# A change to a kernel

A Trainium2 kernel in Tile for eight cores. Each change is traced through the code before it is run; then its result is given, and at the end why.

## The inputs

From the reference program:

~~~python
D_MODEL = 1024
BATCH = 1
SEQ = 512
DEPTH = 2
HEAD_DIM = 64
ROT_DIM = HEAD_DIM // 4
ROPE_THETA = 500000.0
BLOCK = 128
RMS_EPS = 1e-6
LN_EPS = 1e-5
A_HEADS = (D_MODEL // 2) // HEAD_DIM
A_KV_HEADS = 2
A_WINDOW = 128
CONV_CH = D_MODEL // 2
CONV_WIDTH = 31
C_HEADS = (D_MODEL // 2) // HEAD_DIM
DILATED_PAIRS = ((128, 1), (512, 4), (2048, 16))
D_CH = D_MODEL // 2
D_GROUPS = D_CH // HEAD_DIM
CHUNK = 128
D_FF = ((8 * D_MODEL // 3 + 255) // 256) * 256
A_Q = A_HEADS * HEAD_DIM
A_KV = A_KV_HEADS * HEAD_DIM
EVEN_IN = A_Q + 2 * A_KV + 2 * CONV_CH
EVEN_OUT = A_Q + CONV_CH
C_W = C_HEADS * HEAD_DIM
ODD_IN = 3 * C_W + 2 * D_CH
ODD_OUT = C_W + D_CH
N_EVEN = (DEPTH + 1) // 2
N_ODD = DEPTH // 2
kernel_name = 'hybrid_swa_sink_conformer_dilated_gmlp'
_first_inputs = setup_float32
_narrow_inputs = setup_float32
~~~

The reference program's inputs, by name, type and shape, before any split over the cores:

~~~text
x: bfloat16 [1, 512, 1024]
ev_norm_g: bfloat16 [1, 1024]
ev_w_in: bfloat16 [1, 1024, 1792]
ev_sinks: bfloat16 [1, 8]
ev_conv_w: bfloat16 [1, 31, 512]
ev_conv_b: bfloat16 [1, 512]
ev_conv_ln_g: bfloat16 [1, 512]
ev_conv_ln_b: bfloat16 [1, 512]
ev_w_out: bfloat16 [1, 1024, 1024]
od_norm_g: bfloat16 [1, 1024]
od_w_in: bfloat16 [1, 1024, 2560]
od_sgu_ln_g: bfloat16 [1, 512]
od_sgu_ln_b: bfloat16 [1, 512]
od_spatial_w: bfloat16 [1, 8, 128, 128]
od_spatial_b: bfloat16 [1, 8, 128]
od_w_out: bfloat16 [1, 1024, 1024]
ffn_norm_g: bfloat16 [2, 1024]
ffn_w_gate: bfloat16 [2, 1024, 2816]
ffn_w_up: bfloat16 [2, 1024, 2816]
ffn_w_down: bfloat16 [2, 2816, 1024]
final_norm_g: bfloat16 [1024]
~~~

## The kernel

This version passes the check below. Parts that the changes do not touch are left out, as marked.

~~~python
import ml_dtypes
import numpy as np
import concourse.bass as bass
import concourse.tile as tile
from concourse import mybir
BF = mybir.dt.bfloat16
FH = mybir.dt.float16
F32 = mybir.dt.float32
ACT = mybir.ActivationFunctionType
ALU = mybir.AluOpType
AX = mybir.AxisListType
ET = mybir.EngineType
# ... lines 13 to 20 left out
def _consts():
    ident = np.eye(128, dtype=np.float32)
# ... lines 23 to 35 left out
    hi = lg.astype(ml_dtypes.bfloat16).astype(np.float64)
# ... lines 37 to 52 left out
class Planner:
# ... lines 54 to 62 left out
    def add(self, prio, gen):
        at = self.cur["end"] if self.cur else (0.0, "L")
        self.streams.append({"prio": prio, "gen": gen, "end": at, "req": None})
    def put(self, name):
        self.tok[name] = self.cur["end"]
# ... lines 68 to 71 left out
    def give(self, b):
        self.banks[b] = self.cur["end"][0]
# ... lines 74 to 91 left out
    def run(self, idle):
        while self.streams:
# ... lines 94 to 117 left out
            _, st, start = best
# ... lines 119 to 138 left out
def kernel(tc: tile.TileContext, ins: dict, outs: list) -> None:
# ... lines 140 to 146 left out
    V, S, G, T, D = nc.vector, nc.scalar, nc.gpsimd, nc.tensor, nc.sync
# ... lines 148 to 153 left out
    ):
        P = Planner(7)
        put = P.put
        held = {}
        def bank(dt=F32):
            i = P.take()
            t_ = pp.tile([128, 512 if dt == F32 else 1024], dt, name=f"bank{i}", tag=f"bank{i}")
            held[id(t_)] = (t_, i)
            return t_
        def give(t_):
            P.give(held.pop(id(t_))[1])
# ... lines 165 to 176 left out
        S.dma_start(out=idt[:], in_=id_d[:, :])
        ident, half2, perm = idt[:, 0:128], idt[:, 128:192], idt[:, 192:320]
        S.preload_act_table_set("exp_and_others")
        prm0 = wp.tile([8, 128], BF, name="prm0")
        S.dma_start(out=prm0[:], in_=ins["ev_norm_g"][0, :].rearrange("(t p) -> t p", p=128))
        xt = ap.tile([128, 4, 1024], BF, name="xt", tag="big0")
# ... lines 183 to 185 left out
        wev = wp.tile([128, 8, 320], BF, name="wev")
# ... lines 187 to 211 left out
        def bcast64(name, src, off=0):
# ... lines 213 to 223 left out
        def load_ffn(i):
            wg = wp.tile([128, 8, 352], BF, name=f"wg{i}")
            wu = wp.tile([128, 8, 352], BF, name=f"wu{i}")
            wd = wp.tile([128, 3, 1024], BF, name=f"wd{i}")
            for j in range(4):
                rs = slice(j * 256, (j + 1) * 256)
# ... lines 230 to 240 left out
        for i, src in enumerate((ins["ffn_norm_g"][0, :], ins["ffn_norm_g"][1, :], ins["od_norm_g"][0, :], ins["final_norm_g"][:])):
            load(False, out=prm[i * 8:(i + 1) * 8, :], in_=src.rearrange("(t p) -> t p", p=128))
        ffn_w = [load_ffn(0)]
        wod = wp.tile([128, 8, 320], BF, name="wod")
        odw = ins["od_w_in"]
        for dst, off in [(0, 0), (64, 512), (192, 1024), (256, 2048), (128, 1536)]:
            load(out=wod[:, :, dst:dst + 64],
                        in_=odw[0, :, bass.ds(pid * 64 + off, 64)].rearrange("(t p) c -> p t c", p=128))
        clt = wp.tile([128, 1152], BF, name="clt")
        load(out=clt[:], in_=cl_d[:, :])
        mo_hi, mo_lo, triu = clt[:, 0:512], clt[:, 512:1024], clt[:, 1024:1152]
        ws = wp.tile([128, 128], BF, name="ws")
        load(False, out=ws[:], in_=ins["od_spatial_w"][0, bass.ds(pid, 1), :, :].rearrange("o t s -> (o t) s"))
        sb0 = wp.tile([1, 128], BF, name="sb0")
        load(False, out=sb0[:], in_=ins["od_spatial_b"][0, bass.ds(pid, 1), :])
        sgr = wp.tile([2, 2, 64], BF, name="sgr")
        G.memset(sgr[:], 0.0)
        load(False, out=sgr[0:1, 1, :], in_=ins["od_sgu_ln_g"][0:1, bass.ds(pid * 64, 64)])
        sbv = wp.tile([1, 64], BF, name="sbv")
# ... lines 260 to 262 left out
        zb = wp.tile([128, 256], BF, name="zb")
        V.memset(zb[:], 0.0)
        def idle(gap):
            t = P.free_at["T"]
            n = int((gap - 0.6) / 0.213) if t < 0.1 else int((gap - 0.1) * (0.9 / 0.213 if t < 8.6 else 0.55 / 0.13))
            if gap > 0.3:
                for _ in range(min(n, 24)):
                    T.matmul(warm_ps[:, 0:256], lhsT=zb[:, 0:128], rhs=zb[:], start=True, stop=True)
        ident_h = wp.tile([128, 128], FH, name="ident_h")
        V.tensor_copy(ident_h[:], ident)
        ident_2 = wp.tile([128, 128], BF, name="ident_2")
        V.tensor_scalar(ident_2[:], ident, 0.5, None, ALU.mult)
        nhalf = wp.tile([128, 4], F32, name="nhalf")
        G.memset(nhalf[:], -0.5)
        cpk = ap.tile([128, 544], FH, name="cpk")
        G.memset(cpk[:, 0:32], 0.0)
        G.memset(cpk[:, 540:544], 0.0)
        G.memset(cpk[64:128, 285:286], 0.0)
        ones_f = wp.tile([128, 128], F32, name="ones_f")
        G.memset(ones_f[:], 1.0)
        mean_c = wp.tile([128, 1], BF, name="mean_c")
        G.memset(mean_c[:], 1.0 / 1024)
        one_r = wp.tile([128, 64], BF, name="one_r")
# ... lines 286 to 296 stand in the diff
            def gather(dst, src, pat, a2a=False):
                sem = next(sems)
                kw = {"rearrange" if a2a else "repeat": pat}
                n = cc.remote_dma_broadcast_einops(dst, src, remote_sem=sem, **kw)
                cc.wait_inc(sem, n, acquire=[dst])
            for name, t in (("c", 3.1), ("x0", 2.85), ("x1", 3.9), ("cw", 6.2), ("wglu", 6.1), ("x2", 7.5), ("wq", 8.95), ("x3", 9.7),
                            ("rot", 10.5), ("wv", 11.2), ("mask", 11.4), ("convb", 11.6), ("wo0", 18.9), ("xo", 19.0), ("ffn0", 24.5),
                            ("wd0", 27.0), ("odd", 30.6), ("olate", 32.0), ("wo1", 40.2), ("ffn1", 46.2), ("wd1", 49.2)):
                P.load(name, t)
            def cut(s):
                return slice(s * 256, (s + 1) * 256)
            hi = slice(64, 128)
# ... lines 309 to 317 stand in the diff
            vE = ap.tile([128, 4, 64], FH, name="vE")
            catE = ap.tile([128, 512], FH, name="catE")
            wsT = ap.tile([128, 128], BF, name="wsT")
            kc = ap.tile([128, 128], F32, name="kc")
            scol = ap.tile([128, 1], F32, name="scol")
            qkO = ap.tile([64, 2, 512], FH, name="qkO", tag="qkE")
            vO = ap.tile([128, 4, 64], FH, name="vO")
            catO = ap.tile([128, 512], BF, name="catO")
            hres = [None, None]
            def mine(s, name, shape, dt, tag=None):
                return ap.tile(shape, dt, name=f"{name}{s}", tag=f"{tag or name}{s}")
            def setup():
                yield "T", 0.1, ["c"], 1
                b = bank(BF)
# ... lines 332 to 337 stand in the diff
                yield "V", 0.08
                V.tensor_copy(wcol[:, 0:16], b[:, 8:24])
                yield "G", 1.85
                G.tensor_tensor(wdiag[:], half2.unsqueeze(1).to_broadcast([128, 16, 64]),
                                wcol[:, 0:16].unsqueeze(2).to_broadcast([128, 16, 64]), ALU.mult)
                put("wdiag")
                yield "V", 0.08
# ... lines 345 to 355 stand in the diff
                    yield "S", 1.04, [f"x{t}"]
                    S.activation(junk[:], xt[:, t, :], ACT.Square, scale=1.0 / 32, accum_out=ss[:, t:t + 1])
                else:
                    yield "V", 1.14, [f"x{t}"]
                    V.scalar_tensor_tensor(junk[:], xt[:, t, :], 1.0 / 1024, xt[:, t, :], ALU.mult, ALU.mult, accum_out=ss[:, t:t + 1])
                yield "G", 0.68
# ... lines 362 to 386 stand in the diff
            def proj(ps, lhs, s, half):
                for dt in range(4 * half, 4 * half + 4):
                    T.matmul(ps, lhsT=lhs(dt), rhs=xT[:, 2 * s:2 * s + 2, dt, :], start=dt == 0, stop=dt == 7)
            def pow_small(rg, v, eps):
                yield "G", 0.15 + 0.34 + 0.16 * 2
                G.tensor_scalar(rg, v, eps, None, ALU.add)
                G.tensor_tensor(rg, rg, nhalf[:, 0:2], ALU.pow)
            def bn_send(i, s, src):
                st = mine(s, "st", [128, 2, 6], F32)
                yield "V", 0.27
                for e in range(2):
                    V.bn_stats(st[:, e, :], src[:, e, :])
                yield "X", 0.14
                gather(r_st[i][s][:], st[:].rearrange("p a b -> p (a b)"), "R p f -> S p R f")
            def ln_norm(rst, src, s, eps):
                mv = mine(s, "mv", [128, 2, 2], F32)
                yield "V", 0.24
                for e in range(2):
                    V.bn_aggr(mv[:, e, :], rst[:, :, e * 6:(e + 1) * 6])
                rg = mine(s, "rg", [128, 2], F32)
                yield from pow_small(rg[:], mv[:, :, 1], eps)
                n_ = mine(s, "lnn", [128, 2, 64], FH)
                yield "V", 0.3
                for e in range(2):
                    V.tensor_scalar(n_[:, e, :], src[:, e, :], mv[:, e, 0:1], rg[:, e:e + 1], ALU.subtract, ALU.mult)
# ... lines 412 to 429 stand in the diff
                for e in range(2):
                    yield "T", 0.47, [f"cpk{s}", "wdiag"] + (["cpk0"] if s else []), int(e == 0)
                    if e == 0:
                        ps = bank()
                    t = 2 * s + e
                    for p in range(16):
                        T.matmul(ps[:, e * 64:(e + 1) * 64], lhsT=cpk[:, t * 128 + 2 * p:t * 128 + 2 * p + 128], rhs=wdiag[:, p, :],
                                 start=p == 0, stop=p == 15)
                put(f"conv{s}")
                cv = mine(s, "cv", [128, 2, 64], F32)
                yield "V", 0.2
                V.tensor_tensor(cv[:], ps[:, 0:128].rearrange("p (a b) -> p a b", a=2),
                                convb[:].unsqueeze(1).to_broadcast([128, 2, 64]), ALU.add)
                give(ps)
                yield from bn_send(0, s, cv)
                n_ = yield from ln_norm(r_st[0][s], cv, s, 1e-5)
                yield "T", 0.15, None, 1
                b = bank(FH)
                for e in range(2):
                    T.transpose(b[hi, e * 128:(e + 1) * 128], n_[:, e, :], ident_h[:])
                put(f"lt{s}")
                z = mine(s, "z", [128, 256], F32)
                t_ = mine(s, "sg", [128, 256], F32)
                yield "S", 0.57, [f"lt{s}", "wcol"]
                S.activation(t_[hi, :], b[hi, 0:256], ACT.Tanh, scale=wcol[hi, 16:17], bias=wcol[hi, 17:18])
                S.activation(z[hi, :], b[hi, 0:256], ACT.Identity, scale=wcol[hi, 16:17], bias=wcol[hi, 17:18])
                give(b)
                yield "V", 0.34
                V.scalar_tensor_tensor(catE[hi, cut(s)], t_[hi, :], 1.0, z[hi, :], ALU.add, ALU.mult)
                put(f"catc{s}")
            def rotary(raw, qk, s, nm):
                tt = mine(s, "tt", [128, 2, 256], FH)
                yield "V", 0.34
                V.tensor_tensor(tt[:], rot[:, :, cut(s)], raw[:].unsqueeze(1).to_broadcast([128, 2, 256]), ALU.mult)
                yield "T", 0.45, None, 1
                b = bank()
                for w in range(2):
                    c = slice(w * 64, w * 64 + 64)
                    T.matmul(b[0:64, cut(w)], lhsT=ident_h[:, c], rhs=tt[:, 0, :], start=True, stop=False)
                    T.matmul(b[0:64, cut(w)], lhsT=perm[:, c], rhs=tt[:, 1, :], start=False, stop=True)
                put(f"rt{nm}{s}")
                yield "S", 0.27
                S.copy(qk[:, 0, cut(s)], b[0:64, 0:256])
                put(f"q{nm}{s}")
                yield "V", 0.34, [f"rt{nm}{s}"]
                V.tensor_copy(qk[:, 1, cut(s)], b[0:64, 256:512])
                give(b)
                put(f"k{nm}{s}")
            def softmax(b, lo, n, hi_, p_, nm):
                m_ = ap.tile([128, 1], F32, name=f"m_{nm}", tag=f"m_{nm}")
                l_ = ap.tile([128, 1], F32, name=f"l_{nm}", tag=f"l_{nm}")
                yield "V", 0.07 + (hi_ - lo) * 0.00104
                V.tensor_reduce(m_[:], b[:, lo:hi_], axis=AX.X, op=ALU.max, negate=True)
                yield "S", 0.24 + (hi_ - lo) * 0.00083
                S.activation(p_[:, lo:hi_], b[:, lo:hi_], ACT.Exp, bias=m_[:], accum_out=l_[:])
                give(b)
                yield "V", 0.2 + (n - lo) * 0.0003
                V.reciprocal(l_[:], l_[:])
                V.tensor_scalar(p_[:, lo:n], p_[:, lo:n], l_[:], None, ALU.mult)
            def blk_e(blk):
# ... lines 490 to 492 left out
                b = bank()
                T.matmul(b[:, lo:257], lhsT=ident, rhs=mask_e[:, lo:257], start=True, stop=True)
                T.matmul(b[:, lo:256], lhsT=qkE[:, 0, blk * 128:(blk + 1) * 128],
                         rhs=qkE[:, 1, blk * 128 - 128 + lo:(blk + 1) * 128], start=False, stop=True, skip_group_check=True)
                p_ = mine(blk, "prob", [128, 512], FH)
                yield from softmax(b, lo, 256, 257, p_, f"{blk}")
                yield "T", 0.15, None, 1
                b = bank(FH)
                for h in range(2):
                    if blk or h:
                        T.transpose(b[:, h * 128:(h + 1) * 128], p_[:, h * 128:(h + 1) * 128], ident_h[:])
                pT = mine(blk, "pT", [128, 512], FH)
                if e:
                    yield "S", 0.27
                    S.copy(pT[:, lo:256], b[:, lo:256])
                else:
                    yield "V", 0.2
                    V.tensor_copy(pT[:, lo:256], b[:, lo:256])
                give(b)
                yield "T", 0.15, ["-", f"ve{s}", "ve0"], 1
                ps = bank()
                if blk > 0:
                    T.matmul(ps[0:64, 0:128], lhsT=vE[:, blk - 1, :], rhs=pT[:, 0:128], start=True, stop=False)
                T.matmul(ps[0:64, 0:128], lhsT=vE[:, blk, :], rhs=pT[:, 128:256], start=blk == 0, stop=True)
                yield "S", 0.2
                S.copy(catE[0:64, blk * 128:(blk + 1) * 128], ps[0:64, 0:128])
                give(ps)
# ... lines 520 to 544 stand in the diff
                yield "T", 0.3, ["xo"], 1
                b = bank(BF)
                for dt in range(8):
                    T.transpose(b[:, dt * 64:(dt + 1) * 64], xo[:, dt * 128:(dt + 1) * 128], ident[0:64, 0:64])
                T.transpose(b[:, 512:544], prm[:], ident[0:32, 0:32])
                b4 = b[:, 0:512].rearrange("p (t s k) -> p s t k", t=8, s=2)
                for s in range(2):
                    yield "S", 0.27
                    h0 = mine(s, "h0", [128, 8, 32], F32, tag="hrTrue")
                    S.copy(h0[:], b4[:, s])
                    hres[s] = h0
                yield "V", 0.1
                V.tensor_copy(gcol[:, 8:40], b[:, 512:544])
                give(b)
                put("own")
            def out_rows(wo, src, dep, s, nm):
                for dt in range(8):
                    yield "T", 0.17, ["-", dep] if dt == 0 else None, int(dt == 0)
                    if dt == 0:
                        ps = bank()
                    c = dt * 32
                    for r in range(8):
                        T.matmul(ps[:, c:c + 32], lhsT=wo[:, r, dt * 128:(dt + 1) * 128],
                                 rhs=src[:, r, :], start=r == 0, stop=r == 7)
# ... lines 569 to 618 stand in the diff
                ps = []
                for j in range(2):
                    for ft in range(3):
                        for o in range(2):
                            for dt in range(4 * j, 4 * j + 4):
                                if dt % 2 == 0:
                                    yield "T", 0.22, [f"xn{s}_{nm}_{j}", f"ffn{i}"], int(dt == 0 and o == 0), 10 + 2 * i + s
                                if dt == 0 and o == 0:
                                    ps.append(bank())
                                T.matmul(ps[ft][0:M[ft], cut(o)], lhsT=w[o][:, dt, ft * 128:ft * 128 + M[ft]], rhs=xr[:, dt, :, :],
# ... lines 629 to 653 stand in the diff
                        for ft in range(3):
                            m = M[ft]
                            T.matmul(pd[:, cut(e)], lhsT=w[2][0:m, ft, dt * 128:(dt + 1) * 128], rhs=h[0:m, ft, :], start=ft == 0, stop=ft == 2)
                    put(f"pd{i}{s}{d2}")
                    P.add(s, evac(i, s, d2, pd, part))
                for j in range(4):
                    yield "T", 0.23, [f"pt{i}{s}{j}"], int(j == 0)
                    if j == 0:
                        sm = bank()
                    for r in range(8):
                        T.matmul(sm[:, j * 64:(j + 1) * 64], lhsT=ident_2[:], rhs=r_pt[i][s][j][:, r, :], start=r == 0, stop=r == 7)
                    put(f"pc{s}_{'24'[i]}_{j}")
                return sm
            def evac(i, s, d2, pd, part):
                src = pd[:].rearrange("p (e s k) -> p s e k", e=2, s=8)
                dst = part[:, d2]
                if d2 % 2 == 0:
                    yield "V", 0.6, [f"pd{i}{s}{d2}"]
                    V.tensor_copy(dst, src)
                else:
                    yield "S", 0.48, [f"pd{i}{s}{d2}"]
                    S.copy(dst, src)
                give(pd)
# ... lines 677 to 682 stand in the diff
                T.transpose(b[:, 0:128], ws[:], ident)
                T.transpose(b[:, 128:130], sgr[:].rearrange("p a b -> p (a b)"), ident[0:2, 0:2])
                yield "V", 0.14
                V.tensor_tensor(wsT[:], b[:, 0:128], triu, ALU.mult)
                yield "V", 0.07
                V.tensor_scalar(scol[:], b[:, 128:129], 0.5, None, ALU.mult)
                give(b)
                yield "T", 0.1, None, 1
                b = bank()
                T.matmul(b[0:1, 0:128], lhsT=one_r[:, 0:1], rhs=wsT[:], start=True, stop=True)
# ... lines 693 to 699 left out
                T.matmul(b[hi, 128:256], lhsT=sbf[:], rhs=wr[:], start=True, stop=True)
                T.matmul(b[hi, 256:384], lhsT=one_r[0:1, :], rhs=sb0[:], start=True, stop=True)
                yield "V", 0.2
                V.tensor_scalar(kc[hi, :], b[hi, 128:256], 0.5, None, ALU.mult)
                yield "V", 0.2
                V.scalar_tensor_tensor(kc[hi, :], b[hi, 256:384], 0.5, kc[hi, :], ALU.mult, ALU.add)
                give(b)
                put("oset")
            def gelu2(dst, x, q_, n, shp):
                yield "S", 0.1 + n * 0.00083
                S.activation(q_, x, ACT.Square)
                yield "V", 0.07 + n * 0.0005
                V.tensor_scalar(q_, q_, 0.044715, 1.0, ALU.mult, ALU.add)
                yield "V", 0.07 + n * 0.00104
                V.tensor_tensor(q_, q_, x, ALU.mult)
                yield "S", 0.1 + n * 0.00083
                S.activation(q_, q_, ACT.Tanh, scale=0.7978845608028654)
                yield "V", 0.07 + n * 0.00104
                V.scalar_tensor_tensor(dst, q_, 1.0, x, ALU.add, ALU.mult)
            def vg_o(s):
                xr = r_xn[1][s]
                for j in range(2):
                    yield "T", 0.45, [f"xn{s}_2_{j}", "odd"], 1 if j == 0 else 0
                    if j == 0:
                        pv = bank()
                    for dt in range(4 * j, 4 * j + 4):
                        for e in range(2):
                            T.matmul(pv[:, e * 128:(e + 1) * 128], lhsT=xr[:, dt, 4 * e:4 * e + 4, :].rearrange("p a b -> p (a b)"), rhs=wod[:, dt, 192:320],
                                     start=dt == 0 and e == 0, stop=dt == 7, skip_group_check=True)
# ... lines 729 to 738 stand in the diff
                pm = bank()
                for e in range(2):
                    T.matmul(pm[hi, e * 128:(e + 1) * 128], lhsT=n_[:, e, :], rhs=wsT[:], start=True, stop=True)
                z = mine(s, "zm", [128, 2, 128], F32, tag="z")
                yield "V", 0.34
                V.scalar_tensor_tensor(z[hi], pm[hi, 0:256].rearrange("p (a b) -> p a b", a=2), scol[hi, :],
                                       kc[hi, :].unsqueeze(1).to_broadcast([64, 2, 128]), ALU.mult, ALU.add)
                give(pm)
# ... lines 747 to 755 stand in the diff
            def u_o(s):
                xr = r_xn[1][s]
                for dt in range(8):
                    if dt % 4 == 0:
                        yield "T", 0.44, [f"xn{s}_2_1", "odd"], int(dt == 0)
                    if dt == 0:
                        pu = bank()
# ... lines 763 to 771 stand in the diff
                for j in range(2):
                    yield "T", 0.45, [f"xn{s}_2_{j}", "odd"], 1 if j == 0 else 0
                    if j == 0:
                        pq = bank()
# ... lines 776 to 783 stand in the diff
                s, e = i // 2, i % 2
                n = (i + 1) * 128
                yield "T", 3 * n / 2400, [f"qo{s}", f"ko{s}", "ko0"], 1
                b = bank()
                T.matmul(b[:, 0:n], lhsT=ident, rhs=mo_hi[:, 512 - n:512], start=True, stop=False)
                T.matmul(b[:, 0:n], lhsT=ident, rhs=mo_lo[:, 512 - n:512], start=False, stop=True)
                T.matmul(b[:, 0:n], lhsT=qkO[:, 0, i * 128:(i + 1) * 128], rhs=qkO[:, 1, 0:n], start=False, stop=True, skip_group_check=True)
                p_ = mine(i, "prob", [128, 512], FH)
                yield from softmax(b, 0, n, n, p_, f"{i}")
                yield "T", 0.06 * (i + 1), None, 1
                tb = bank(FH)
                for j in range(i + 1):
                    T.transpose(tb[:, j * 128:(j + 1) * 128], p_[:, j * 128:(j + 1) * 128], ident_h[:])
                pT = mine(i, "pT", [128, 512], FH)
                if e:
                    yield "S", 0.06 + n * 0.00083
                    S.copy(pT[:, 0:n], tb[:, 0:n])
                else:
                    yield "V", 0.07 + n * 0.00055
                    V.tensor_copy(pT[:, 0:n], tb[:, 0:n])
                give(tb)
                yield "T", 0.06 * (i + 1), ["-", f"vo{s}", "vo0"], 1
                po = bank()
                for j in range(i + 1):
                    T.matmul(po[0:64, 0:128], lhsT=vO[:, j, :], rhs=pT[:, j * 128:(j + 1) * 128], start=j == 0, stop=j == i)
                yield "S", 0.2
                S.copy(catO[0:64, i * 128:(i + 1) * 128], po[0:64, 0:128])
                give(po)
                put(f"catp{i}")
            def main(s):
# ... lines 814 to 823 stand in the diff
                P.add(s, blk_o(2 * s))
                P.add(s, blk_o(2 * s + 1))
# ... lines 826 to 856 stand in the diff
                P.add(2 + s, v_e(s))
                P.add(s, blk_e(2 * s))
                P.add(s, blk_e(2 * s + 1))
            P.add(3, own_rows())
            P.add(6, odd_setup())
            for s in range(2):
                P.add(s, main(s))
            P.run(idle)
        for s in range(2):
            for g_ in range(4):
                q_ = S if s and g_ % 2 else D
                q_.dma_start(out=out[0, s * 256:(s + 1) * 256, g_ * 256:(g_ + 1) * 256].rearrange("(r p) d -> p r d", p=32),
                             in_=r_y[s][g_ * 32:(g_ + 1) * 32])
~~~

## The check

Each version is built for the chip and then run in the instruction-level simulator with its race detector on. The run must end, and the outputs must be finite and agree with the reference within bounds. A version can fail by a data race, a semaphore race, a deadlock, NaN or inf, wrong values, a read of memory that it has not written, or a refusal by the build. The simulator fills memory that was never written with NaN and refuses most reads of bytes that still belong to an earlier tile. Tile gives a tile its slot at its first write; tiles of one tag take their slots in the order in which the code first writes them, while other ready work may be reordered; a deadlock over slots is found when the kernel is built.

## Change 1, to the kernel above

~~~diff
--- before.py
+++ after.py
@@ -286,11 +286,12 @@
         G.memset(one_r[:], 1.0)
         r_st = [[ap.tile([128, 8, 12], F32, name=f"r_st{i}_{s}") for s in range(2)] for i in range(2)]
         r_cat = [[ap.tile([128, 8, 32], (FH, BF)[i], name=f"r_cat{i}_{s}") for s in range(2)] for i in range(2)]
-        r_xn = [[ap.tile([128, 8, 8, 32], FH, name=f"r_xn{i}_{s}") for s in range(2)] for i in range(3)]
+        r_xn = [[ap.tile([128, 8, 8, 32], BF, name=f"r_xn{i}_{s}") for s in range(2)] for i in range(3)]
         r_pt = [[[ap.tile([128, 8, 64], BF, name=f"r_pt{i}_{s}_{j}") for j in range(4)] for s in range(2)] for i in range(2)]
+        r_rb = [[ap.tile([128, 8, 32], F32, name=f"r_rb{i}_{s}") for s in range(2)] for i in range(3)]
         r_y = [ap.tile([128, 8, 256], BF, name=f"r_y{s}") for s in range(2)]
         shared = []
-        for grp in (*r_st, *r_cat, *r_xn, *r_pt[0], *r_pt[1], r_y):
+        for grp in (*r_st, *r_cat, *r_xn, *r_rb, *r_pt[0], *r_pt[1], r_y):
             shared += [t_[:] for t_ in grp]
         with tc.collective(replica_groups=[list(range(8))], sems=56, shared_outs=shared) as cc:
             sems = iter(list(cc.sems))
@@ -309,9 +310,9 @@
             ss = ap.tile([128, 4], F32, name="ss")
             rstd0 = ap.tile([128, 4], F32, name="rstd0")
             gcol = wp.tile([128, 40], BF, name="gcol")
-            xT = ap.tile([128, 4, 8, 128], FH, name="xT", tag="big1")
-            wgl = ap.tile([128, 8, 128], FH, name="wgl")
-            wqv = ap.tile([128, 8, 192], FH, name="wqv")
+            xT = ap.tile([128, 4, 8, 128], BF, name="xT", tag="big1")
+            rb0 = ap.tile([128, 512], F32, name="rb0")
+            gcf = wp.tile([128, 8], F32, name="gcf")
             wcol = ap.tile([128, 18], F32, name="wcol")
             wdiag = ap.tile([128, 16, 64], BF, name="wdiag")
             qkE = ap.tile([64, 2, 512], FH, name="qkE")
@@ -332,6 +333,7 @@
                 T.transpose(b[:, 0:8], prm0[:], ident[0:8, 0:8])
                 yield "V", 0.08
                 V.tensor_copy(gcol[:, 0:8], b[:, 0:8])
+                V.tensor_copy(gcf[:], b[:, 0:8])
                 put("g0")
                 yield "T", 0.1, ["cw"]
                 T.transpose(b[:, 8:26], cwr[:].rearrange("p a b -> p (a b)"), ident[0:18, 0:18])
@@ -345,11 +347,6 @@
                 V.tensor_scalar(wcol[:, 16:18], b[:, 24:26], 0.5, None, ALU.mult)
                 give(b)
                 put("wcol")
-            def fold(dst, src, dep, name, e):
-                n = src.shape[2]
-                yield e, 0.07 + n * 8 * (0.00104 if e == "V" else 0.00175), [dep, "g0"]
-                (V if e == "V" else G).tensor_tensor(dst, src, gcol[:, 0:8].unsqueeze(2).to_broadcast([128, 8, n]), ALU.mult)
-                put(name)
             def sumsq(t):
                 junk = mine(t % 2, "junk", [128, 1024], BF, tag="hff")
                 if t % 2 == 0:
@@ -362,25 +359,29 @@
                 G.tensor_scalar(rstd0[:, t:t + 1], ss[:, t:t + 1], 1e-6, None, ALU.add)
                 G.tensor_tensor(rstd0[:, t:t + 1], rstd0[:, t:t + 1], nhalf[:, 0:1], ALU.pow)
                 put(f"rs{t}")
+                dg = mine(t, "rdg", [128, 128], F32)
+                yield "V", 0.14
+                V.tensor_scalar(dg[:], ident, rstd0[:, t:t + 1], None, ALU.mult)
+                yield "T", 0.25, None, 1
+                b = bank()
+                T.matmul(b[:, 0:128], lhsT=ones_f[:], rhs=dg[:], start=True, stop=True)
+                yield "S", 0.2
+                S.copy(rb0[:, t * 128:(t + 1) * 128], b[:, 0:128])
+                give(b)
+                put(f"rb{t}")
             def flip(t):
-                xs = mine(t % 2, "xs", [128, 1024], FH)
-                if t % 2:
-                    yield "S", 0.95, [f"rs{t}"]
-                    S.activation(xs[:], xt[:, t, :], ACT.Copy, scale=rstd0[:, t:t + 1])
-                else:
-                    yield "V", 0.4, [f"rs{t}"]
-                    V.tensor_scalar(xs[:], xt[:, t, :], rstd0[:, t:t + 1], None, ALU.mult)
-                yield "T", 0.45, None, 1
-                b = bank(FH)
+                yield "T", 0.45, [f"x{t}", "c"], 1
+                b = bank(BF)
                 for dt in range(8):
-                    T.transpose(b[:, dt * 128:(dt + 1) * 128], xs[:, dt * 128:(dt + 1) * 128], ident_h[:])
+                    T.transpose(b[:, dt * 128:(dt + 1) * 128], xt[:, t, dt * 128:(dt + 1) * 128], ident)
                 put(f"f{t}")
                 b3 = b[:].rearrange("p (a b) -> p a b", a=8)
-                yield "S", 0.37, [f"f{t}"]
-                S.copy(xT[:, t, 5:8, :], b3[:, 5:8, :])
+                yield "S", 0.78, [f"f{t}", "g0"]
+                for dt in range(5, 8):
+                    S.activation(xT[:, t, dt, :], b3[:, dt, :], ACT.Copy, scale=gcf[:, dt:dt + 1])
                 put(f"xTb{t}")
-                yield "V", 0.4, [f"f{t}"]
-                V.tensor_copy(xT[:, t, 0:5, :], b3[:, 0:5, :])
+                yield "V", 0.73, [f"f{t}", "g0"]
+                V.tensor_tensor(xT[:, t, 0:5, :], b3[:, 0:5, :], gcol[:, 0:5].unsqueeze(2).to_broadcast([128, 5, 128]), ALU.mult)
                 put(f"xT{t}")
                 yield "V", 0.0, [f"xT{t}", f"xTb{t}"]
                 give(b)
@@ -412,18 +413,21 @@
                 return n_
             def conv_e(s):
                 for half in range(2):
-                    yield "T", 0.43, [f"xT{2 * s}", f"xT{2 * s + 1}", f"xTb{2 * s}", f"xTb{2 * s + 1}", "wgl"], int(half == 0)
+                    yield "T", 0.43, [f"xT{2 * s}", f"xT{2 * s + 1}", f"xTb{2 * s}", f"xTb{2 * s + 1}", "wglu"], int(half == 0)
                     if half == 0:
                         ps = bank()
-                    proj(ps[:, 0:256], lambda dt: wgl[:, dt, :], s, half)
+                    proj(ps[:, 0:256], lambda dt: wev[:, dt, 128:256], s, half)
                 put(f"gl{s}")
+                zc = mine(s, "zc", [128, 256], F32, tag="gs")
+                yield "V", 0.34, ["-", f"rb{2 * s}", f"rb{2 * s + 1}"]
+                V.tensor_tensor(zc[:], ps[:, 0:256], rb0[:, cut(s)], ALU.mult)
+                give(ps)
                 th = mine(s, "th", [64, 256], F32, tag="z")
-                yield "S", 0.31
-                S.activation(th[:], ps[hi, 0:256], ACT.Tanh, scale=0.5)
+                yield "S", 0.26
+                S.activation(th[:], zc[hi, :], ACT.Tanh, scale=0.5)
                 o = 30 + s * 256
                 yield "V", 0.34
-                V.scalar_tensor_tensor(cpk[0:64, o:o + 256], th[:], 1.0, ps[0:64, 0:256], ALU.add, ALU.mult)
-                give(ps)
+                V.scalar_tensor_tensor(cpk[0:64, o:o + 256], th[:], 1.0, zc[0:64, :], ALU.add, ALU.mult)
                 yield "G", 0.34
                 G.tensor_copy(cpk[hi, o - 1:o + 255], cpk[0:64, o:o + 256])
                 put(f"cpk{s}")
@@ -520,25 +524,26 @@
                 put(f"cata{blk}")
             def qk_e(s):
                 for half in range(2):
-                    yield "T", 0.43, [f"xT{2 * s}", f"xT{2 * s + 1}", f"xTb{2 * s}", f"xTb{2 * s + 1}", "wqk"], int(half == 0)
+                    yield "T", 0.43, [f"xT{2 * s}", f"xT{2 * s + 1}", f"xTb{2 * s}", f"xTb{2 * s + 1}", "wq"], int(half == 0)
                     if half == 0:
                         ps = bank()
-                    proj(ps[:, 0:256], lambda dt: wqv[:, dt, 0:128], s, half)
+                    proj(ps[:, 0:256], lambda dt: wev[:, dt, 0:128], s, half)
                 put(f"qkp{s}")
                 raw = mine(s, "raw", [128, 256], FH)
-                yield "S", 0.27, [f"qkp{s}"]
-                S.copy(raw[:], ps[:, 0:256])
+                yield "V", 0.34, [f"qkp{s}", f"rb{2 * s}", f"rb{2 * s + 1}"]
+                V.tensor_tensor(raw[:], ps[:, 0:256], rb0[:, cut(s)], ALU.mult)
                 give(ps)
                 yield "V", 0.0, ["-", "rot"]
                 yield from rotary(raw, qkE, s, "e")
             def v_e(s):
-                yield "T", 0.45, [f"xT{2 * s}", f"xT{2 * s + 1}", f"xTb{2 * s}", f"xTb{2 * s + 1}", "wvf"], 1
+                yield "T", 0.45, [f"xT{2 * s}", f"xT{2 * s + 1}", f"xTb{2 * s}", f"xTb{2 * s + 1}", "wv"], 1
                 ps = bank()
                 for e in range(2):
                     for dt in range(8):
-                        T.matmul(ps[:, e * 64:(e + 1) * 64], lhsT=xT[:, 2 * s + e, dt, :], rhs=wqv[:, dt, 128:192], start=dt == 0, stop=dt == 7)
-                yield "S", 0.17
-                S.copy(vE[:, 2 * s:2 * s + 2, :], ps[:, 0:128].rearrange("p (a b) -> p a b", a=2))
+                        T.matmul(ps[:, e * 64:(e + 1) * 64], lhsT=xT[:, 2 * s + e, dt, :], rhs=wev[:, dt, 256:320], start=dt == 0, stop=dt == 7)
+                yield "S", 0.3, ["-", f"rs{2 * s}", f"rs{2 * s + 1}"]
+                for e in range(2):
+                    S.activation(vE[:, 2 * s + e, :], ps[:, e * 64:(e + 1) * 64], ACT.Copy, scale=rstd0[:, 2 * s + e:2 * s + e + 1])
                 give(ps)
                 put(f"ve{s}")
             def own_rows():
@@ -569,50 +574,90 @@
                     if dt % 2:
                         put(f"pc{s}_{nm}_{dt // 2}")
                 return ps
-            def finish_rows(s, ps, gi, nm, dt_=FH, sink=None):
+            def add_rows(s, ps, gi, nm):
                 h = hres[s]
                 h2 = mine(s, f"h{nm}", [128, 8, 32], F32, tag="hr" + str(nm in "24"))
-                hg = mine(s, "hg", [128, 8, 32], F32)
+                hg = mine(s, "hg", [128, 8, 32], BF)
                 sq_ = mine(s, "sqn", [128, 8, 32], BF)
+                hres[s] = h2
                 for j in range(2):
                     d4 = slice(4 * j, 4 * j + 4)
-                    yield "V", 0.2, [f"pc{s}_{nm}_{2 * j + 1}"]
+                    yield "V", 0.2, [f"pc{s}_{nm}_{2 * j + 1}", "own"]
                     V.tensor_tensor(h2[:, d4, :], h[:, d4, :], ps[:, j * 128:(j + 1) * 128].rearrange("p (a b) -> p a b", a=4), ALU.add)
                     put(f"h2{s}_{nm}_{j}")
+                    P.add(s, hg_part(s, j, h2, hg, gi, nm))
                     yield "S", 0.2
                     S.activation(sq_[:, d4, :], h2[:, d4, :], ACT.Square)
                     put(f"sq{s}_{nm}_{j}")
-                    yield "G", 0.36, [f"h2{s}_{nm}_{j}", "own"]
-                    G.tensor_tensor(hg[:, d4, :], h2[:, d4, :], gcol[:, gi * 8 + 4 * j:gi * 8 + 4 * j + 4].unsqueeze(2).to_broadcast([128, 4, 32]), ALU.mult)
-                    put(f"hg{s}_{nm}_{j}")
-                hres[s] = h2
+                return hg, sq_
+            def hg_part(s, j, h2, hg, gi, nm):
+                d4 = slice(4 * j, 4 * j + 4)
+                yield ("V", 0.2) if j else ("G", 0.36)
+                (V if j else G).tensor_tensor(hg[:, d4, :], h2[:, d4, :],
+                                              gcol[:, gi * 8 + 4 * j:gi * 8 + 4 * j + 4].unsqueeze(2).to_broadcast([128, 4, 32]), ALU.mult)
+                put(f"hg{s}_{nm}_{j}")
+                if nm != "4":
+                    yield "X", 0.73
+                    gather(r_xn[int(nm) - 1][s][:, d4, :, :], hg[:, d4, :], "R p t k -> S p t R k")
+                    put(f"xn{s}_{nm}_{j}")
+            def finish_rows(s, ps, gi, nm):
+                hg, sq_ = yield from add_rows(s, ps, gi, nm)
                 ms = ps[:, 256:512]
                 for j in range(2):
-                    yield "T", 0.11, [f"sq{s}_{nm}_{j}"]
+                    yield "T", 0.08, [f"sq{s}_{nm}_{j}"]
                     for dt in range(4 * j, 4 * j + 4):
                         T.matmul(ms[0:32, 64:65], lhsT=sq_[:, dt, :], rhs=mean_c[:], start=dt == 0, stop=dt == 7)
                 r_ = mine(s, "rn", [32, 1], F32)
                 yield "V", 0.07
                 V.tensor_scalar(r_[:], ms[0:32, 64:65], 1e-6, None, ALU.add)
-                yield "G", 0.7
+                yield "G", 0.94
                 G.tensor_tensor(r_[:], r_[:], nhalf[0:32, 0:1], ALU.pow)
                 rd = mine(s, "rd", [32, 32], F32)
                 G.tensor_scalar(rd[:], ident[0:32, 0:32], r_[:], None, ALU.mult)
-                yield "T", 0.08
+                yield "T", 0.13
                 T.matmul(ms[:, 0:32], lhsT=ones_f[0:32, :], rhs=rd[:], start=True, stop=True, skip_group_check=True)
-                xn = mine(s, "xn" if sink is not None else "yT", [128, 8, 32], dt_, tag="xn")
-                put(f"ms{s}_{nm}")
+                rb = mine(s, "rb", [128, 32], F32)
+                yield "S", 0.12
+                S.copy(rb[:], ms[:, 0:32])
+                give(ps)
+                yield "X", 0.18
+                gather(r_rb[int(nm) - 1][s][:], rb[:], "R p f -> S p R f")
+                put(f"rr{s}_{nm}")
+            def finish_y(s, ps, gi, nm):
+                hg, sq_ = yield from add_rows(s, ps, gi, nm)
+                P.add(s, flip_y(s, hg, nm))
+                ms = ps[:, 256:512]
                 for j in range(2):
-                    d4 = slice(4 * j, 4 * j + 4)
-                    yield "V", 0.2, [f"ms{s}_{nm}", f"hg{s}_{nm}_{j}"]
-                    V.tensor_tensor(xn[:, d4, :], hg[:, d4, :], ms[:, 0:32].unsqueeze(1).to_broadcast([128, 4, 32]), ALU.mult)
-                    if j:
-                        give(ps)
-                    if sink is not None:
-                        yield "X", 0.73
-                        gather(sink[:, d4, :, :], xn[:, d4, :], "R p t k -> S p t R k")
-                        put(f"xn{s}_{nm}_{j}")
-                return xn
+                    yield "T", 0.12, [f"sq{s}_{nm}_{j}"]
+                    for dt in range(4 * j, 4 * j + 4):
+                        T.matmul(ms[:, 64:65], lhsT=sq_[:, dt, :].unsqueeze(1).to_broadcast([128, 4, 32]), rhs=mean_c[:], start=dt == 0, stop=dt == 7)
+                r_ = ry[s] = mine(s, "ry", [128, 1], F32)
+                yield "V", 0.07
+                V.tensor_scalar(r_[:], ms[:, 64:65], 1e-6, None, ALU.add)
+                give(ps)
+                yield "G", 0.6
+                G.tensor_tensor(r_[:], r_[:], nhalf[:, 0:1], ALU.pow)
+                put(f"ry{s}")
+            ry = [None, None]
+            def flip_y(s, hg, nm):
+                y = mine(s, "y", [128, 256], BF, tag="raw")
+                for e in range(2):
+                    yield "T", 0.22, [f"hg{s}_{nm}_{e}"], int(e == 0)
+                    if e == 0:
+                        b = bank(BF)
+                    for g_ in (2 * e, 2 * e + 1):
+                        for c in range(2):
+                            T.transpose(b[g_ * 32:(g_ + 1) * 32, c * 128:(c + 1) * 128], hg[:, 2 * g_ + c, :], ident)
+                put(f"yt{s}")
+                for e in range(2):
+                    hp = slice(e * 64, e * 64 + 64)
+                    yield "V", 0.2, [f"yt{s}", f"ry{s}"]
+                    V.tensor_scalar(y[hp, :], b[hp, 0:256], ry[s][hp, :], None, ALU.mult)
+                    put(f"y{s}_{e}")
+                    if e:
+                        give(b)
+                    yield "X", 0.73
+                    gather(r_y[s][hp], y[hp, :], "R p f -> S p R f")
             M = (128, 128, 96)
             def ffn(i, s, nm):
                 w, xr = ffn_w[i], r_xn[2 * i][s]
@@ -629,25 +674,14 @@
                                          start=dt == 0 and o == 0, stop=dt == 7, skip_group_check=True)
                         put(f"gu{i}{s}{ft}")
                 h = mine(s, "hff", [128, 3, 256], BF, tag="hff")
-                th, a_ = {}, {}
+                rb = r_rb[2 * i][s][:].rearrange("p a b -> p (a b)")
+                th, gs, g2 = {}, {}, {}
                 for ft in range(3):
-                    m = M[ft]
-                    th[ft] = mine(s, f"th{ft}", [128, 256], F32, tag=("z", "sg", "dg")[ft])
-                    yield "S", 0.3, [f"gu{i}{s}{ft}"]
-                    S.activation(th[ft][0:m, :], ps[ft][0:m, 0:256], ACT.Tanh, scale=0.5)
-                    put(f"th{i}{s}{ft}")
-                for ft in range(3):
-                    m = M[ft]
-                    yield "V", 0.34, [f"th{i}{s}{ft}"]
-                    V.scalar_tensor_tensor(th[ft][0:m, :], th[ft][0:m, :], 1.0, ps[ft][0:m, 0:256], ALU.add, ALU.mult)
-                    yield "V", 0.34
-                    V.tensor_tensor(h[0:m, ft, :], th[ft][0:m, :], ps[ft][0:m, 256:512], ALU.mult)
-                    give(ps[ft])
-                    put(f"hf{i}{s}{ft}")
+                    P.add(s, act(i, s, nm, ft, ps[ft], h, rb))
                 part = ap.tile([128, 4, 8, 2, 32], BF, name="part", tag=f"big{s}")
                 for d2 in range(4):
                     for e in range(2):
-                        yield "T", 0.34, [f"hf{i}{s}2", f"wd{i}"], int(e == 0), 10 + 2 * i + s
+                        yield "T", 0.34, [f"hf{i}{s}0", f"hf{i}{s}1", f"hf{i}{s}2", f"wd{i}"], int(e == 0), 10 + 2 * i + s
                         if e == 0:
                             pd = bank()
                         dt = 2 * d2 + e
@@ -677,6 +711,25 @@
                 yield "X", 0.37
                 gather(r_pt[i][s][d2][:], part[:, d2].rearrange("p s a b -> p (s a b)"), "R p (S f) -> S p R f", a2a=True)
                 put(f"pt{i}{s}{d2}")
+            def act(i, s, nm, ft, ps, h, rb):
+                m = M[ft]
+                th = mine(s, f"th{ft}", [128, 256], F32, tag=("z", "sg", "dg")[ft])
+                gs = mine(s, f"gs{ft}", [128, 256], F32, tag="gs" + ("", "1", "2")[ft])
+                g2 = mine(s, f"g2{ft}", [128, 256], F32)
+                yield "V", 0.34, [f"gu{i}{s}{ft}", f"rr{s}_{nm}"]
+                V.tensor_tensor(gs[0:m, :], ps[0:m, 0:256], rb[0:m, :], ALU.mult)
+                put(f"gs{i}{s}{ft}")
+                yield "S", 0.27
+                S.activation(th[0:m, :], gs[0:m, :], ACT.Tanh, scale=0.5)
+                put(f"th{i}{s}{ft}")
+                yield "G", 0.4, [f"gs{i}{s}{ft}"]
+                G.tensor_tensor(g2[0:m, :], gs[0:m, :], rb[0:m, :], ALU.mult)
+                yield "V", 0.34, ["-", f"th{i}{s}{ft}"]
+                V.scalar_tensor_tensor(th[0:m, :], th[0:m, :], 1.0, g2[0:m, :], ALU.add, ALU.mult)
+                yield "V", 0.34
+                V.tensor_tensor(h[0:m, ft, :], th[0:m, :], ps[0:m, 256:512], ALU.mult)
+                give(ps)
+                put(f"hf{i}{s}{ft}")
             def odd_setup():
                 yield "T", 0.1, ["olate"], 1
                 b = bank(BF)
@@ -729,10 +782,20 @@
                 put(f"vg{s}")
                 p3 = pv[:, 0:256].rearrange("p (a b) -> p a b", a=2)
                 gg = mine(s, "gg", [128, 2, 64], F32)
-                xg = mine(s, "xg", [128, 2, 64], F32, tag="hg")
-                yield from gelu2(gg[:], p3[:, :, 64:128], xg[:], 128, None)
+                xg = mine(s, "xg", [128, 2, 64], F32)
+                gx = mine(s, "gx", [128, 2, 64], F32)
+                rc = mine(s, "rc", [128, 2], F32)
+                yield "T", 0.1, ["-", f"rr{s}_2"]
+                for e in range(2):
+                    T.matmul(pv[:, 256 + e:257 + e], lhsT=r_rb[1][s][0:1, 4 * e:4 * e + 4, :].rearrange("p a b -> p (a b)"), rhs=ones_f[0:1, 0:1],
+                             start=True, stop=True, skip_group_check=True)
+                yield "V", 0.07
+                V.tensor_copy(rc[:], pv[:, 256:258])
+                yield "V", 0.2
+                V.tensor_tensor(gx[:], p3[:, :, 64:128], rc[:].unsqueeze(2).to_broadcast([128, 2, 64]), ALU.mult)
+                yield from gelu2(gg[:], gx[:], xg[:], 128, None)
                 put(f"gg{s}")
-                P.add(4 + s, vo_copy(s, p3, pv))
+                P.add(4 + s, vo_copy(s, p3, pv, rc))
                 yield from bn_send(1, s, gg)
                 n_ = yield from ln_norm(r_st[1][s], gg, s, 4e-5)
                 yield "T", 0.15, ["-", "oset"], 1
@@ -747,9 +810,10 @@
                 yield "V", 0.34, ["-", f"u{s}"]
                 V.tensor_tensor(catO[hi, cut(s)], z[hi].rearrange("p a b -> p (a b)"), u_t[s][hi, :], ALU.mult)
                 put(f"catd{s}")
-            def vo_copy(s, p3, pv):
-                yield "S", 0.17, [f"gg{s}"]
-                S.copy(vO[:, 2 * s:2 * s + 2, :], p3[:, :, 0:64])
+            def vo_copy(s, p3, pv, rc):
+                yield "S", 0.3, [f"gg{s}"]
+                for e in range(2):
+                    S.activation(vO[:, 2 * s + e, :], p3[:, e, 0:64], ACT.Copy, scale=rc[:, e:e + 1])
                 give(pv)
                 put(f"vo{s}")
             u_t = [None, None]
@@ -763,9 +827,12 @@
                     T.matmul(pu[hi, 0:256], lhsT=wod[:, dt, 128:192], rhs=xr[:, dt, :, :], start=dt == 0, stop=dt == 7)
                 u = mine(s, "uT", [128, 256], F32, tag="dg")
                 q_ = mine(s, "uq", [128, 256], F32, tag="sg")
-                yield from gelu2(u[hi, :], pu[hi, 0:256], q_[hi, :], 256, None)
+                ux = mine(s, "ux", [128, 256], F32, tag="gs")
+                yield "V", 0.34, ["-", f"rr{s}_2"]
+                V.tensor_tensor(ux[hi, :], pu[hi, 0:256], r_rb[1][s][hi].rearrange("p a b -> p (a b)"), ALU.mult)
+                give(pu)
+                yield from gelu2(u[hi, :], ux[hi, :], q_[hi, :], 256, None)
                 u_t[s] = u
-                give(pu)
                 put(f"u{s}")
             def qk_o(s):
                 xr = r_xn[1][s]
@@ -776,8 +843,8 @@
                     for dt in range(4 * j, 4 * j + 4):
                         T.matmul(pq[:, 0:256], lhsT=wod[:, dt, 0:128], rhs=xr[:, dt, :, :], start=dt == 0, stop=dt == 7)
                 raw = mine(s, "raw", [128, 256], FH)
-                yield "S", 0.27
-                S.copy(raw[:], pq[:, 0:256])
+                yield "V", 0.34, ["-", f"rr{s}_2"]
+                V.tensor_tensor(raw[:], pq[:, 0:256], r_rb[1][s][:].rearrange("p a b -> p (a b)"), ALU.mult)
                 give(pq)
                 yield from rotary(raw, qkO, s, "o")
             def blk_o(i):
@@ -814,10 +881,9 @@
                 yield "X", 0.18, [f"cata{2 * s}", f"cata{2 * s + 1}", f"catc{s}"]
                 gather(r_cat[0][s][:], catE[:, cut(s)], "R p (S k) -> S p R k", a2a=True)
                 pc = yield from out_rows(wo_ev, r_cat[0][s], "wo0", s, "1")
-                yield "V", 0.0, ["-", "own"]
-                yield from finish_rows(s, pc, 1, "1", sink=r_xn[0][s])
+                yield from finish_rows(s, pc, 1, "1")
                 pc = yield from ffn(0, s, "1")
-                yield from finish_rows(s, pc, 3, "2", sink=r_xn[1][s])
+                yield from finish_rows(s, pc, 3, "2")
                 P.add(s, vg_o(s))
                 P.add(s, qk_o(s))
                 P.add(4 + s, u_o(s))
@@ -826,31 +892,13 @@
                 yield "X", 0.18, [f"catp{2 * s}", f"catp{2 * s + 1}", f"catd{s}"]
                 gather(r_cat[1][s][:], catO[:, cut(s)], "R p (S k) -> S p R k", a2a=True)
                 pc = yield from out_rows(wo_od, r_cat[1][s], "wo1", s, "3")
-                yield from finish_rows(s, pc, 2, "3", sink=r_xn[2][s])
+                yield from finish_rows(s, pc, 2, "3")
                 pc = yield from ffn(1, s, "3")
-                yT = yield from finish_rows(s, pc, 4, "4", dt_=BF)
-                y = mine(s, "y", [128, 256], BF, tag="raw")
-                put(f"yn{s}")
-                for e in range(2):
-                    yield "T", 0.22, [f"yn{s}"], int(e == 0)
-                    if e == 0:
-                        b = bank(BF)
-                    for g_ in (2 * e, 2 * e + 1):
-                        for c in range(2):
-                            T.transpose(b[g_ * 32:(g_ + 1) * 32, c * 128:(c + 1) * 128], yT[:, 2 * g_ + c, :], ident)
-                    hp = slice(e * 64, e * 64 + 64)
-                    yield "V", 0.2
-                    V.tensor_copy(y[hp, :], b[hp, 0:256])
-                    yield "X", 0.73
-                    gather(r_y[s][hp], y[hp, :], "R p f -> S p R f")
-                give(b)
+                yield from finish_y(s, pc, 4, "4")
             for t in range(4):
                 P.add(t // 2, sumsq(t))
                 P.add(t // 2, flip(t))
             P.add(0, setup())
-            P.add(0, fold(wgl[:], wev[:, :, 128:256], "wglu", "wgl", "G"))
-            P.add(0, fold(wqv[:, :, 0:128], wev[:, :, 0:128], "wq", "wqk", "V"))
-            P.add(2, fold(wqv[:, :, 128:192], wev[:, :, 256:320], "wv", "wvf", "G"))
             for s in range(2):
                 P.add(s, conv_e(s))
                 P.add(s, qk_e(s))
~~~

### Trace

1. The diff, in order.
- `r_xn` goes FH to BF. `r_rb` (6 tiles of [128,8,32] F32) is added and joins `shared`.
- `xT` becomes BF, `wgl`/`wqv`/`fold` go, and `rb0`, `gcf` are new. `setup` also fills `gcf`.
- `sumsq` builds `rdg`, one bank, and `rb0`. `flip` transposes raw `xt` and applies the gain on evacuation.
- `conv_e`, `qk_e`, `v_e` read `wev` and scale afterwards. `zc` uses tag "gs".
- `finish_rows` splits into `add_rows`, `hg_part`, a shorter `finish_rows`, `finish_y`, `flip_y`. The FFN activation moves to `act` (tags "gs", "gs1", "gs2", "g2*").
- `vg_o`, `u_o`, `qk_o`, `vo_copy` scale by `r_rb`. `main` loses one "own" wait.

2. Semaphores. Could `next(sems)` run dry at 56? Printed gathers: st 4, cat 4, xn 3·2·2=12, pt 2·2·4=16, y 2·2=4, which is 40. The six `r_rb` gathers make 46. No semaphore is reused.

3. Front end. `flip` needs `x{t}` and "c", then writes 8·128=1024 BF columns, exactly the 2 KiB of `bank(BF)`. S covers dt 5..7 with `gcf`, V covers 0..4 with `gcol`. Both steps wait on "g0", and `put("g0")` stands after both `tensor_copy` calls. The bank is given after `xT{t}` and `xTb{t}`. `xt`, `ident` and the bank are all BF, as a transpose that writes the input dtype requires.

4. `rb0`. `dg` is the F32 diagonal of rstd. `ones_f.T @ dg` gives rstd along columns on every partition, in 128 F32 columns. `S.copy` fills `rb0[:, t*128:(t+1)*128]`, and `rb{t}` follows. `conv_e` and `qk_e` wait on both `rb{2s}` and `rb{2s+1}` before reading `rb0[:, cut(s)]`. `v_e` reads `rstd0` with tokens on partitions and waits on both `rs`. Without `fold`, its loads are still awaited: "wglu", "wq", "wv" are the same names `fold` waited on for the same columns.

5. Can banks jam the planner? `conv_e`, `qk_e`, `v_e` may hold banks while waiting for `rb`, and `sumsq` takes one. Consumers of s=1 need x3 transposed. At most three banks per s wait, six in all, and seven exist. `sumsq` gives its bank after one S copy without depending on those consumers. That closes for the initial phase, apart from planner lines left out.

6. Conv operands. `zc[hi]` to `th` on partitions 0..63 is one ScalarE input. `cpk` takes `th` and `zc[0:64]`, both starting in quadrant 0. The two-quadrant hang stated in the Trainium skill's VectorE page does not apply. Other new pairs agree as well: `pu[hi]` with `r_rb[hi]`, and `gs`, `rb`, `g2` from 0. Each new V op has at most one PSUM input. The new G multiplies read `h2`, `gcol`, `gs`, `rb`, all SBUF.

7. The removed `yield "V", 0.0, ["-", "own"]`. `add_rows` runs `h = hres[s]` before its first yield. Could `h` be None for nm "1"? `hres[s]` is set by `own_rows`, which needs "xo" at 19.0, one 0.3 T step and S steps. `out_rows` needs `wo0` at 18.9 and `cat`, then eight T steps of 0.17. `cat` depends on convb (11.6), a stats gather, the norm, Tanh and a second gather. Even with data at 18.9, dt=7 ends near 20.3, while the own T step can start at 19.0. The first `h2` step still lists "own", which also guards `gcol[:, 8:40]`. The printed times put the assignment first, though no line enforces it; the selection rule is left out. A risk, not a traced failure.

8. `hg_part`. `yield ("V", 0.2) if j else ("G", 0.36)` yields a tuple either way. The two halves are now separate streams, so does `xn{s}_2_1` still imply half 0? `u_o` waits only on `xn{s}_2_1` yet reads dt 0..3. `h2` half 1 needs `pc{s}_2_3`, half 0 only `pc{s}_2_1`, two partial-sum gathers (0.37 each) earlier. For a swap, G would have to delay half 0 by more than that lead; and `u_o` is added only after the `rr` gather. In the usual order half 0's gather is emitted first and `acquire=[dst]` orders the reads. A narrow margin, but the printed timings do not produce the swap.

9. `finish_rows`. The sum of squares lands in `ms[0:32,64:65]`, and `ms[:,0:32]` takes the broadcast matmul. That `start=True` clears bits, not data, and `r_` has already depended on the column. `rb` leaves by S and `give(ps)` follows; `hg` reads `h2`, not the bank. Shapes: rb [128,32] into [128,8,32] with "R p f -> S p R f", like `r_y`.

10. `ffn`/`act`. With raw g,u and scale r: gs=g·r, g2=gs·r, result (tanh+1)·g·r·r·u, the former doubled SwiGLU with both factors scaled. Trips ft=0,1,2 have m=128,128,96. Matmul d2=0 now waits on all three `hf`, and every act gives its bank. Tags are "gs0/gs1", "gs10/gs11", "gs20/gs21": no clash. Tag "z", "sg", "dg" users in the odd layer start after FFN 0's output rows, and FFN 1 after `catd`. No slot cycle.

11. `vg_o`. `rc` uses K=1 F32 matmuls: row 0 of `r_rb`, blocks 4e..4e+3, 128 tokens, into `pv[:,256+e]`. Its start clears bits after the data group ended; `p3` data remain. `rc[:, e]` matches the tokens of `lhsT` in half e. `vo_copy` waits on `gg`, behind `rc`, and gives `pv` afterwards. `u_o` and `qk_o` wait on `rr{s}_2` before reading `r_rb[1][s]`.

12. `finish_y`. `sq_[:, dt, :].unsqueeze(1).to_broadcast([128,4,32])` is 128 stationary columns with a zero outer step: output partition a·32+k holds row k. `flip_y` puts row k of group g at g·32+k, so `ry[hp]` matches. Operands give up to four dims with free steps; the Trainium skill does not say a zero step is barred for weights. `flip_y` waits on both `yt` and `ry` and gives the bank at e=1.

13. Space. New: gs 6 KiB, g2 6, `r_rb` 6, `rb0` 2, `rdg` 2, gx/xg 2. Gone: 5 for folded weights, 4 for `xs`, 1 from `hg`. Growth is near 14 KiB per partition; the total cannot be formed from the printed lines.

14. Values. BF for `r_xn` and `xT` carries 8 bits against bf16 weights, and normalisation after the product is algebraically equal. Sizes stay finite.

15. Weighing. Nothing certain to fail was met. The riskiest access is `h = hres[s]` without its wait, covered only by the 19.0 µs own step preceding `out_rows`; next is the broadcast stationary operand. The forecast is a pass.

Verdict before the run: it passes the check (chance of passing: 72 in 100).

### Result

The version was refused by the build.

~~~text
AssertionError: matmul: the stationary operand (lhsT) lowers to [[256, 128], [0, 4], [1, 32]], which must be a [K, M] pattern with exactly one free dimension (got 3 dims including the partition dim); slice or rearrange lhsT so its free dims merge (the compiler back end: "RHS AP can only have one free dimension")
~~~

## Trying a fix

The build refuses a stationary operand that lowers to [[256, 128], [0, 4], [1, 32]]: row pitch 8·32 = 256 over 128 partitions, then a zero step counted 4, then 32 unit steps. Only `lhsT=sq_[:, dt, :].unsqueeze(1).to_broadcast([128, 4, 32])` in `finish_y`, added by the change, has that shape. Steps 0 and 1 cannot merge into one free dimension, so step 12's acceptance of it was wrong. A repair must still put the 32 row means on each of four partition quadrants for `ry`. Four plain [128, 32] operands do so, writing `ms[a*32:(a+1)*32, 64:65]`; `flip_y` already writes 32-partition outputs at those starts. Each eight-step sum closes before the next opens, and no widened copy takes space. The other printed multi-dimensional stationary operands are contiguous and merge.

~~~diff
--- before.py
+++ after.py
@@ -628,8 +628,8 @@
                 P.add(s, flip_y(s, hg, nm))
                 ms = ps[:, 256:512]
-                for j in range(2):
-                    yield "T", 0.12, [f"sq{s}_{nm}_{j}"]
-                    for dt in range(4 * j, 4 * j + 4):
-                        T.matmul(ms[:, 64:65], lhsT=sq_[:, dt, :].unsqueeze(1).to_broadcast([128, 4, 32]), rhs=mean_c[:], start=dt == 0, stop=dt == 7)
+                yield "T", 0.8, [f"sq{s}_{nm}_0", f"sq{s}_{nm}_1"]
+                for a in range(4):
+                    for dt in range(8):
+                        T.matmul(ms[a * 32:(a + 1) * 32, 64:65], lhsT=sq_[:, dt, :], rhs=mean_c[:], start=dt == 0, stop=dt == 7)
                 r_ = ry[s] = mine(s, "ry", [128, 1], F32)
                 yield "V", 0.07
~~~

Each stationary operand now has one free dimension of 32, and each start flag clears only its own quadrant's bits, so all 128 means are complete before `V` reads column 64. The cost is 32 matmuls in place of 8. Emission reached `finish_y`, so `hres` was set for the rows leading there. What stays open is what the refusal hid: about 14 KiB of added tiles, slot order, and `u_o` waiting only on half 1. A pass is more likely than not. Chance of passing: 77 in 100.

The patched version was refused by the build.

~~~text
ValueError: Not enough space for pool "a" with 131.8125 kb per partition, max_allocated=0 in MemoryType.SB. There was 120.875 kb per partition left
Pool allocated at kernel.py:151
~~~

### A second try, on top of the first

The matmul refusal is gone; it had hidden a space fault. Pool "a" asks for 131.8125 KiB per partition with 120.875 left, an excess of 10.9375. Step 13 saw growth near 14 KiB but had no total. The printed growth includes `g2` 6, `gs1` and `gs2` 4, `rdg` 2 and `gx` 1 KiB over both s, each with slots of its own. Idle slots of enough bytes exist: `tt`, `prob` and `pT` hold 1 KiB each, `cv` 0.5. Both blocks of an s finish before its FFN 0, and its odd blocks lie between FFN 0 and FFN 1. `rdg{t}` feeds `rb{t}`, on which the scores in `prob{t}` depend. `cv` ends before the odd layer. Sharing these frees 6 + 4 + 2 + 1 = 13 KiB and leaves the arithmetic alone.

~~~diff
--- before.py
+++ after.py
@@ -360,5 +360,5 @@
                 G.tensor_tensor(rstd0[:, t:t + 1], rstd0[:, t:t + 1], nhalf[:, 0:1], ALU.pow)
                 put(f"rs{t}")
-                dg = mine(t, "rdg", [128, 128], F32)
+                dg = mine(t, "rdg", [128, 128], F32, tag="prob")
                 yield "V", 0.14
                 V.tensor_scalar(dg[:], ident, rstd0[:, t:t + 1], None, ALU.mult)
@@ -715,6 +715,6 @@
                 m = M[ft]
                 th = mine(s, f"th{ft}", [128, 256], F32, tag=("z", "sg", "dg")[ft])
-                gs = mine(s, f"gs{ft}", [128, 256], F32, tag="gs" + ("", "1", "2")[ft])
-                g2 = mine(s, f"g2{ft}", [128, 256], F32)
+                gs = ap.tile([128, 256], F32, name=f"gs{ft}{s}", tag=(f"gs{s}", f"prob{2 * s}", f"prob{2 * s + 1}")[ft])
+                g2 = ap.tile([128, 256], F32, name=f"g2{ft}{s}", tag=(f"tt{s}", f"pT{2 * s}", f"pT{2 * s + 1}")[ft])
                 yield "V", 0.34, [f"gu{i}{s}{ft}", f"rr{s}_{nm}"]
                 V.tensor_tensor(gs[0:m, :], ps[0:m, 0:256], rb[0:m, :], ALU.mult)
@@ -784,5 +784,5 @@
                 gg = mine(s, "gg", [128, 2, 64], F32)
                 xg = mine(s, "xg", [128, 2, 64], F32)
-                gx = mine(s, "gx", [128, 2, 64], F32)
+                gx = mine(s, "gx", [128, 2, 64], F32, tag="cv")
                 rc = mine(s, "rc", [128, 2], F32)
                 yield "T", 0.1, ["-", f"rr{s}_2"]
~~~

Thirteen KiB freed exceeds the 10.9375 KiB missing, with about 2 KiB to spare. No shared slot grows: `gs` and `g2` are 1,024 bytes, `rdg` and `gx` 512. Every pair of users in one slot is separated by data or by `main`'s order, so no slot cycle should arise. Remaining risks are a later pool outside the printed lines, and races or values that no run has yet reached, chiefly `u_o` reading half 0 while waiting on half 1. Chance of passing: 77 in 100.

The patched version passed the check.

The pass confirms both cures: four plain operands give the same 128 means, and the shared slots fit pool "a". It was not run on a chip. Given up are slots of their own and the start of the sums after the first `sq` half. No run tested the sharing hunks alone: `gs`/`g2` free 10 KiB, and by count `rdg` or `gx` would supply the rest. Multiplying `gs` by `rb` in place, once Tanh has read it, was another place to save: it would drop the 6 KiB of `g2`.

## Why change 1 failed

The deciding rule stands in the build's message: a stationary operand is [K, M] with one free dimension. Two free dimensions that both count more than one merge only if the outer step equals the inner step times the inner count. Before the change, `finish_rows` used plain `sq_[:, dt, :]` with `ms[0:32, 64:65]`.

The second fault follows from another rule: a pool reserves, for each tag, its slots at the size of the largest tile of that tag, whether or not their uses overlap in time. The old tags fitted; the new ones did not. Tiles whose uses follow one another can share a tag, at the cost of waiting for the last use of the one before.

On a chip. The build refuses this version, so no program exists and nothing reaches a chip.

The trace in hindsight. Step 12 went wrong. It reached the exact operand, "128 stationary columns with a zero outer step", then let it go because a zero step was not known to be barred for weights, relying on operands having up to four dims. Closing on the absence of a rule left the count of free dimensions untested.

The printed code offered a contrast. Other multi-dimensional `lhsT` operands merge to one free dimension: `xr[:, dt, 4 * e:4 * e + 4, :].rearrange("p a b -> p (a b)")` has steps 32 and 1 with inner count 32. The broadcast was the only printed `lhsT` that could not merge. Step 15 then ranked it second to `h = hres[s]`, whose lost wait the patched version also lacks. The passing run shows that the emission order held there and for `u_o`; the planner's selection rule is left out, so the printed lines do not prove either order.

Step 13 raised the matter of the second fault and left it open, and step 15 did not carry it into the weighing. It also misses a removal. The printed tags give gs 6, g2 6, `r_rb` 6, `rb0` 2, `rdg` 2, `gx`/`xg` 2 KiB, which is 24, plus about 0.3 for small tiles. The removals given there are 10, but the two 0.5 KiB tiles of tag "xn" in the old `finish_rows` go as well, so 11 go and the growth on the printed lines is nearer 13.3 KiB. Step 5 has a slip too: it lets `v_e` hold its bank while waiting for `rb`, but `v_e` waits on `rs`, as step 4 says.

To carry over. When a change gives a matmul a broadcast or sliced stationary operand, write out its step and count pairs and check that the free dimensions merge into one; a step of 0 outside a longer run does not. When it also adds many KiB of tiles and the total is unknown, count that as a risk of its own in the forecast.
